# A change to a kernel

A Trainium2 kernel in Tile for eight cores. Each change is traced through the code before it is run; then its result is given, and at the end why.

## The inputs

From the reference program:

~~~python
D_MODEL = 1024
BATCH = 1
SEQ = 256
DEPTH = 2
GRID_W = 64
CTX_LEN = 256
N_EVEN = (DEPTH + 1) // 2
N_ODD = DEPTH // 2
EPS = 1e-6
A_CH = D_MODEL // 2
CONV_K = 31
B_CH = D_MODEL // 2
B_HEADS = 8
B_HD = B_CH // B_HEADS
CHUNK = 128
IN_E = 2 * A_CH + 2 * B_CH
QK_NOPE = 128
QK_ROPE = 64
V_HD = 128
MLA_HEADS = D_MODEL // V_HD
Q_RANK = 384
KV_RANK = 256
IN_O = Q_RANK + KV_RANK + QK_ROPE
ROPE_AXIS = QK_ROPE // 2
ROPE_FREQS = ROPE_AXIS // 2
ROPE_BASE = 10000.0
Q_BLOCK = 128
ATTN_SCALE = (QK_NOPE + QK_ROPE) ** -0.5
D_FF = 2816
N_EXPERTS = 8
TOP_K = 2
D_EXPERT = 3584
kernel_name = 'hybrid_conv_gmlp_mla_moe_dit'
_drawn_inputs = setup_float32
def setup_float32(seed: int = 0) -> dict:
    key = jax.random.key(0)
    ks = iter(jax.random.split(key, 64))
    def nrm(shape, s=1.0):
        return jax.random.normal(next(ks), shape, jnp.float32) * s
    def gain(shape):
        return 1.0 + nrm(shape, 0.02)
    D = D_MODEL
    return {
        'x': nrm((BATCH, SEQ, D)),
        'c': nrm((BATCH, D)),
        'ctx': nrm((BATCH, CTX_LEN, D)),
        'c_ctx': nrm((D,)),
        'w_ada': nrm((DEPTH, D, 6 * D), 0.5 * D ** -0.5),
        'b_ada': nrm((DEPTH, 6 * D), 0.02),
        'norm_g': gain((DEPTH, 2, D)),
        'e_w_in': nrm((N_EVEN, D, IN_E), D ** -0.5),
        'e_conv_w': nrm((N_EVEN, CONV_K, A_CH), CONV_K ** -0.5),
        'e_conv_b': nrm((N_EVEN, A_CH), 0.02),
        'e_ln_a_g': gain((N_EVEN, A_CH)),
        'e_ln_a_b': nrm((N_EVEN, A_CH), 0.02),
        'e_ln_v_g': gain((N_EVEN, B_CH)),
        'e_ln_v_b': nrm((N_EVEN, B_CH), 0.02),
        'e_w_s': nrm((N_EVEN, B_HEADS, CHUNK, CHUNK), CHUNK ** -0.5),
        'e_b_s': gain((N_EVEN, B_HEADS, CHUNK)),
        'e_w_out': nrm((N_EVEN, A_CH + B_CH, D), (A_CH + B_CH) ** -0.5),
        'e_ffn_w1': nrm((N_EVEN, D, D_FF), D ** -0.5),
        'e_ffn_w3': nrm((N_EVEN, D, D_FF), D ** -0.5),
        'e_ffn_w2': nrm((N_EVEN, D_FF, D), D_FF ** -0.5),
        'o_w_in': nrm((N_ODD, D, IN_O), D ** -0.5),
        'o_g_q': gain((N_ODD, Q_RANK)),
        'o_g_kv': gain((N_ODD, KV_RANK)),
        'o_w_uq': nrm((N_ODD, Q_RANK, MLA_HEADS * (QK_NOPE + QK_ROPE)), Q_RANK ** -0.5),
        'o_w_ukv': nrm((N_ODD, KV_RANK, MLA_HEADS * (QK_NOPE + V_HD)), KV_RANK ** -0.5),
        'o_w_o': nrm((N_ODD, MLA_HEADS * V_HD, D), (MLA_HEADS * V_HD) ** -0.5),
        'o_router': nrm((N_ODD, D, N_EXPERTS), D ** -0.5),
        'o_exp_w1': nrm((N_ODD, N_EXPERTS, D, D_EXPERT), D ** -0.5),
        'o_exp_w3': nrm((N_ODD, N_EXPERTS, D, D_EXPERT), D ** -0.5),
        'o_exp_w2': nrm((N_ODD, N_EXPERTS, D_EXPERT, D), D_EXPERT ** -0.5),
        'final_g': gain((D,)),
    }
def setup_float32(seed=0):
    import zlib
    import numpy as np
    out = dict(_drawn_inputs(seed))
    spreads = {}
    factors = {'ctx': 2.992,
     'norm_g': 3.029,
     'e_conv_b': 8.0,
     'e_ln_a_g': 22.596,
     'e_ln_a_b': 25.029,
     'e_ln_v_g': 8.0,
     'e_ln_v_b': 8.0,
     'e_b_s': 8.0,
     'o_g_q': 8.0,
     'o_g_kv': 8.0,
     'final_g': 19.71}
    for name, (base, spread) in spreads.items():
        noise = np.random.default_rng([zlib.crc32(name.encode()), seed]).standard_normal(out[name].shape)
        drawn = base * np.exp(spread * noise) if base else spread * noise
        out[name] = __import__('jax').numpy.asarray(drawn.astype(out[name].dtype))
    for name, factor in factors.items():
        out[name] = (out[name] * factor).astype(out[name].dtype)
    return out
def setup_inputs():
    return {k: jnp.asarray(v).astype(jnp.bfloat16) for k, v in setup_float32(0).items()}
~~~

## The kernel

This version passes the check below. Parts that the changes do not touch are left out, as marked.

~~~python
import numpy as np
import ml_dtypes
import concourse.bass as bass
from concourse import mybir
from concourse.dve_ops import TENSOR_MUL_SAT
FP = mybir.dt.float32
BF = mybir.dt.bfloat16
F16 = mybir.dt.float16
I32 = mybir.dt.int32
U32 = mybir.dt.uint32
A = mybir.AluOpType
AF = mybir.ActivationFunctionType
AX = mybir.AxisListType.X
EPS = 1e-6
ALL8 = ("core_a", "core_b", "hbm")
def input_shard_spec():
    s = {}
    s["x"] = (None, ALL8, None)
    s["ctx"] = (None, ALL8, None)
    s["c"] = (None, ALL8)
    s["c_ctx"] = (ALL8,)
    s["w_ada"] = (None, ALL8, None)
    s["e_conv_w"] = (None, None, ALL8)
    for n in ("e_conv_b", "e_ln_v_g", "e_ln_v_b"):
        s[n] = (None, ALL8)
    s["e_w_s"] = (None, ALL8, None, None)
    s["e_b_s"] = (None, ALL8, None)
    for n in ("e_ffn_w1", "e_ffn_w3", "o_w_uq", "o_w_ukv"):
        s[n] = (None, None, ALL8)
    s["e_ffn_w2"] = (None, ALL8, None)
    s["o_exp_w1"] = (None, None, None, ALL8)
    s["o_exp_w3"] = (None, None, None, ALL8)
    s["o_exp_w2"] = (None, None, ALL8, None)
    s["final_g"] = (ALL8,)
    return s
def _consts():
# ... lines 37 to 41 left out
    bf[:, 384:512] = 1.0
    for b in range(4):
        for i in range(16):
# ... lines 45 to 51 stand in the diff
    ang = np.stack([row[:, None] * inv, col[:, None] * inv], 1)
    C = np.cos(ang)
    S = np.sin(ang)
# ... lines 55 to 64 left out
def kernel(tc, ins, outs, dbg=None):
    with tc.sbuf_pool(name="com", bufs=1) as com, tc.sbuf_pool(name="sm", bufs=1) as sm, \
            tc.sbuf_pool(name="X", bufs=1) as X:
        _body(tc, ins, outs, com, sm, X, dbg)
def _body(tc, ins, outs, com, sm, X, dbg):
    pp_c = tc.psum_pool(name="ps", bufs=8)
    pp = pp_c.__enter__()
    nc = tc.nc
    V, S, T, G, Q = nc.vector, nc.scalar, nc.tensor, nc.gpsimd, nc.sync
    if dbg is None:
# ... lines 75 to 91 stand in the diff
    rE1 = com.tile([128, 8, 128], FP, name="rE1")
    rSt = com.tile([128, 8, 8], FP, name="rSt")
    HT = com.tile([128, 8, 512], F16, name="HT")
    HT2 = HT
    recA = com.tile([128, 8, 32], F16, name="recA")
    L = com.tile([128, 8, 64], F16, name="L")
# ... lines 98 to 101 left out
    RT = com.tile([128, 2, 18], FP, name="RT")
    recY = recF[:].bitcast(BF).rearrange("p b c -> p (b c)").rearrange("p (R f) -> p R f", R=8)
    H = HT[:].rearrange("p R f -> p (R f)")[:, 0:2048].rearrange("p (a c) -> p a c", a=2)
# ... lines 105 to 119 stand in the diff
    kt_t = nc.inline_tensor(kt_d, name="ckt")
# ... lines 121 to 169 stand in the diff
        if e % 2 == 0:
            o13, o2 = base, base + 14336
        else:
            o13, o2 = base + 6144, base
        wt = ex[("t", e // 2)] if e % 2 else X.tile([128, 1024], BF, name=f"ext{e}", offset=XS[s] + 20480)
        ex[("t", e // 2)] = wt
        w13 = X.tile([128, 8, 2, 448], BF, name=f"ex13_{e}", offset=o13)
# ... lines 177 to 191 stand in the diff
    grow = sm.tile([5, 128], BF, name="grow")
    with tc.collective(replica_groups=GRP, sems=15,
                       shared_outs=[t[:] for t in (rE0, rE1, rSt, HT, recA, L, recF, recL, recO, recX, RT, rZ)]) as cc:
        sems = list(cc.sems)
        def bcast(dsts, srcs, pat, **kw):
            s = sems.pop(0)
            n = 0
            for d, m in zip(dsts, srcs):
                n += cc.remote_dma_broadcast_einops(d, m, remote_sem=s, **kw, **pat)
            cc.wait_inc(s, n, acquire=list(dsts))
        AGP = dict(repeat="R p f -> S p R f")
# ... lines 203 to 219 stand in the diff
        for t in range(16):
            T.matmul(pa[:, 2 * t:2 * t + 2], wada[:, 0, t * 128:t * 128 + 128], scT[:], start=True, stop=True)
        sE0 = sm.tile([128, 32], FP, name="sE0")
        V.tensor_copy(sE0[:], pa[:])
        bcast([rE0[:]], [sE0[:]], AGP)
        ada0 = sm.tile([128, 2, 8, 2], FP, name="ada0")
        V.tensor_reduce(ada0[:].rearrange("p v k w -> p (v k w)"), rE0[:].rearrange("p R t -> p t R"), axis=AX, op=A.add)
        def mod_tables(tag, src, l, vs, n):
            t0 = sm.tile([128, 8, 2], FP, name=f"mt{tag}")
            Gm = sm.tile([128, 4, 2, 2], FP, name=f"mg{tag}")
            Sh = sm.tile([128, 4, 2, 2], FP, name=f"ms{tag}")
            bc = lambda ap: ap.unsqueeze(2).broadcast_to([128, 8, 2])
            V.tensor_tensor(t0[:], src(vs[1]), bc(bada[:, l, vs[1], :]), op=A.add)
            V.scalar_tensor_tensor(Gm[:].rearrange("p kk g w -> p g kk w"), t0[:].rearrange("p (g kk) w -> p g kk w", g=2), 1.0,
                                   bc(ng[:, l, n, :]).rearrange("p (g kk) w -> p g kk w", g=2), op0=A.add, op1=A.mult) if False else None
            V.tensor_scalar_add(t0[:], t0[:], 1.0)
            V.tensor_tensor(Gm[:].rearrange("p kk g w -> p g kk w"), t0[:].rearrange("p (g kk) w -> p g kk w", g=2),
                            bc(ng[:, l, n, :]).rearrange("p (g kk) w -> p g kk w", g=2), op=A.mult)
            V.tensor_tensor(Sh[:].rearrange("p kk g w -> p g kk w"), src(vs[0]).rearrange("p (g kk) w -> p g kk w", g=2),
                            bc(bada[:, l, vs[0], :]).rearrange("p (g kk) w -> p g kk w", g=2), op=A.add)
            return Gm, Sh
        def rstd_of(xin, tag):
            junk = X.tile([128, 512], BF, name=f"junk{tag}", offset=XW + 14336)
            ss = sm.tile([128, 1], FP, name=f"ss{tag}")
# ... lines 244 to 252 stand in the diff
            V.tensor_scalar_mul(xn[:], xin, rs[:])
            pt = PS([128, 1024], F16)
            for kk in range(4):
                T.transpose(pt[:, kk * 128:kk * 128 + 128], xn[:, kk * 128:kk * 128 + 128], idh[:])
            hm = X.tile([128, 512], FP, name=f"hm{tag}", offset=XW + 16384)
            pay = X.tile([128, 512], F16, name=f"pay{tag}", offset=XW + 18432)
            b32 = lambda t: t[:].rearrange("p kk g w -> p (kk g w)").unsqueeze(2).broadcast_to([128, 16, 32])
            v3 = lambda ap: ap.rearrange("p (t l) -> p t l", l=32)
            V.tensor_tensor(v3(hm[:]), v3(pt[:, 0:512]), b32(Gm), op=A.mult)
            V.tensor_tensor(v3(pay[:]), v3(hm[:]), b32(Sh), op=A.add)
            return pay
# ... lines 264 to 270 stand in the diff
        for k in range(31):
            V.tensor_scalar_mul(diag[:, k, :], ident, mph[:, k:k + 1])
        HTv = HT[:].rearrange("p R (kk g w l) -> p kk g w R l", kk=4, g=2, w=2)
        apad = X.tile([128, 288], F16, name="apad", offset=XW + 19456)
        V.memset(apad[:], 0.0)
        def chan(q):
# ... lines 277 to 283 stand in the diff
        th = X.tile([128, 256], FP, name="th", offset=XW + 21568)
        S.activation(th[:], psg[:], AF.Tanh, scale=0.5)
        psa = chan(0)
        V.scalar_tensor_tensor(apad[:, 15:271], th[:], 1.0, psa[:], op0=A.add, op1=A.mult)
        psv = PS([128, 4, 64])
        for w in range(2):
# ... lines 290 to 296 stand in the diff
        S.activation(gv[:], psv[:], AF.Gelu_apprx_tanh)
        st = sm.tile([128, 8], FP, name="st")
        V.tensor_tensor(gv2[:], gv[:], gv[:], op=A.mult)
        V.tensor_reduce(st[:, 0:4], gv[:], axis=AX, op=A.add)
        V.tensor_reduce(st[:, 4:8], gv2[:], axis=AX, op=A.add)
        bcast([rSt[:]], [st[:]], AGP)
# ... lines 303 to 305 left out
        psc = PS([128, 256])
# ... lines 307 to 309 left out
        V.tensor_scalar_add(ac[:].rearrange("p S l -> p (S l)"), psc[:], mp[:, 31:32])
        A2A = dict(rearrange="R p S f -> S p R f")
        bcast([recA[:]], [ac[:]], A2A)
        sst = sm.tile([128, 8], FP, name="sst")
        V.tensor_reduce(sst[:], rSt[:].rearrange("p R t -> p t R"), axis=AX, op=A.add)
        V.tensor_scalar_mul(sst[:], sst[:], 1.0 / 512)
# ... lines 316 to 322 stand in the diff
        V.tensor_tensor(gv[:], gv[:], bc4(sst[:, 0:4]), op=A.subtract)
        V.tensor_tensor(gv[:], gv[:], bc4(rv[:]), op=A.mult)
        V.tensor_tensor(gv[:], gv[:], lb(0), op=A.mult)
        V.tensor_tensor(vh[:], gv[:], lb(1), op=A.add)
        pss = PS([128, 2, 128])
        for w in range(2):
            for a in range(2):
                T.matmul(pss[w * 64:w * 64 + 64, a, :], vh[:, w * 2 + a, :], wsT[:], start=True, stop=True)
        bo = X.tile([128, 8, 32], F16, name="bo", offset=XW + 24128)
        V.tensor_tensor(gv2[:].rearrange("p a c -> p (a c)").rearrange("p (a c) -> p a c", a=2), pss[:],
# ... lines 333 to 383 stand in the diff
            V.tensor_copy(hi[:], cols)
            V.tensor_tensor(lo[:], cols, hi[:], op=A.subtract)
# ... lines 386 to 393 stand in the diff
                for i in range(2):
                    T.matmul(ps[g * 64:g * 64 + 64, kk * 128:kk * 128 + 128], exps[i][:, 2 * k:2 * k + 2, :], ident,
                             start=(i == 0), stop=(i == 1))
            out = sm.tile([128, 512], FP, name=f"rb{tag}", tag="rbout", bufs=3)
            S.copy(out[:], ps[:])
            return out
        def cols2(tag, src, bias):
            t = sm.tile([128, 8, 2], FP, name=f"cl{tag}")
            if len(src.shape) == 2:
                src = src.unsqueeze(2).broadcast_to([128, 8, 2])
# ... lines 404 to 418 stand in the diff
                T.matmul(psx[g * 64:g * 64 + 64, :], L[:, R, :], wout[:, R, g * 512:g * 512 + 512], start=(R == 0), stop=(R == 7))
        x1 = sm.tile([128, 512], FP, name="x1", tag="xr", bufs=2)
        tm = X.tile([128, 512], FP, name="tm1", offset=XW + 16384)
# ... lines 422 to 441 stand in the diff
            p1, p3 = PS([128, 512]), PS([128, 512])
            for ps, wf in ((p1, wf1), (p3, wf3)):
                for k in range(8):
                    c0 = ((k % 4) * 2 + k // 4) * 64
                    T.matmul(ps[0:M, :].rearrange("p (R l) -> p R l", R=8), wf[:, k, m * 128:m * 128 + M], HT2[:, :, c0:c0 + 64],
                             start=(k == 0), stop=(k == 7))
            sl = X.tile([128, 512], F16, name=f"sl{m}", offset=XW + 20544)
            S.activation(sl[0:M], p1[0:M], AF.Silu)
            gt = X.tile([128, 4, 8, 16], F16, name=f"gt{m}", offset=XS[2] + 33792 + m * 1024)
            v4 = lambda t: t[0:M].rearrange("p (R b i) -> p R b i", R=8, b=4)
            V.tensor_tensor(gt[0:M].rearrange("p b R i -> p R b i"), v4(sl), v4(p3), op=A.mult)
            gts.append(gt)
        yf = X.tile([128, 4, 1024], F16, name="yf", offset=XS[2])
        for b in range(4):
            for hh in range(2):
                ps = PS([128, 512])
                for m in range(3):
                    M = 128 if m < 2 else 96
                    T.matmul(ps[:], gts[m][0:M, b], wf2[0:M, m, hh * 512:hh * 512 + 512], start=(m == 0), stop=(m == 2))
                (V.tensor_copy if hh else S.copy)(yf[:, b, hh * 512:hh * 512 + 512], ps[:])
        s = sems.pop(0)
        n = 0
        for b in range(4):
            n += cc.remote_dma_broadcast_einops(recF[:, b, :], yf[:, b, :], remote_sem=s, rearrange="R (S i) c -> S (R i) c")
        cc.wait_inc(s, n, acquire=[recF[:]])
        psx = PS([128, 512])
# ... lines 468 to 470 left out
        x2 = sm.tile([128, 512], FP, name="x2", tag="xr", bufs=2)
        tm = X.tile([128, 512], FP, name="tm2", offset=XW + 16384)
# ... lines 473 to 480 stand in the diff
        gl = sm.tile([128, 5], FP, name="gl")
        V.tensor_copy(gl[:], pt[:, 0:5])
        wuqh = X.tile([128, 3, 192], F16, name="wuqh", offset=XS[2] + 38912)
        wukvh = X.tile([128, 2, 256], F16, name="wukvh", offset=XS[2] + 40064)
        wrot = X.tile([128, 3, 64], F16, name="wrot", offset=XS[2] + 41088)
        for k in range(3):
            V.tensor_scalar_mul(wuqh[:, k, :], wuq[:, k, :], gl[:, k:k + 1])
        for k in range(2):
            V.tensor_scalar_mul(wukvh[:, k, :], wukv[:, k, :], gl[:, 3 + k:4 + k])
# ... lines 490 to 493 left out
        pay = norm_T(x2[:], "n2", Gm2, Sh2)
        psq = PS([128, 512])
        for k in range(8):
            c0 = ((k % 4) * 2 + k // 4) * 64
            T.matmul(psq[0:64, 0:384], pay[:, c0:c0 + 64], owin[:, k, 0:384], start=(k == 0), stop=(k == 7))
            T.matmul(psq[64:128, 0:320], pay[:, c0:c0 + 64], owin[:, k, 384:704], start=(k == 0), stop=(k == 7))
        junk = X.tile([128, 512], BF, name="junkq", offset=XW + 14336)
        ssq = sm.tile([128, 1], FP, name="ssq")
# ... lines 502 to 509 stand in the diff
        V.tensor_scalar_mul(qn[64:128, 0:256], psq[64:128, 0:256], rq[64:128])
        r1 = X.tile([128, 64], FP, name="r1", offset=XW + 16384)
        r2 = X.tile([128, 64], FP, name="r2", offset=XW + 16640)
        kp = psq[64:128, 256:320]
        V.tensor_tensor(r1[64:128], kp, ktab[64:128, 0:64], op=A.mult)
        h4 = lambda ap: ap.rearrange("p (x h f) -> p x h f", x=2, h=2)
        for h in range(2):
            V.tensor_tensor(h4(r2[64:128])[:, :, h, :], h4(kp)[:, :, 1 - h, :], h4(ktab[64:128, 64:128])[:, :, h, :], op=A.mult)
        V.tensor_tensor(qn[64:128, 256:320], r1[64:128], r2[64:128], op=A.add)
        pt = PS([128, 1024], F16)
        pl = X.tile([128, 288], F16, name="pl", offset=XW + 16896)
        for k in range(3):
            T.transpose(pt[:, k * 128:k * 128 + 128], qn[:, k * 128:k * 128 + 128], idh[:])
        ptv = pt[:, 0:384].rearrange("p (k l) -> p k l", k=3)
# ... lines 524 to 529 stand in the diff
        psr = PS([128, 256])
        r8 = lambda ap: ap.rearrange("p (R l) -> p R l", R=8)
# ... lines 532 to 541 left out
        V.tensor_tensor(qr1[0:64], psr[0:64], cf[0:64, 256:512], op=A.mult)
        V.tensor_tensor(qr2[0:64], psr[64:128], cf[64:128, 256:512], op=A.mult)
        V.tensor_tensor(qr[0:64], qr1[0:64], qr2[0:64], op=A.add)
        psk = PS([128, 512])
# ... lines 546 to 549 left out
        psv = PS([128, 4, 128])
        for t in range(4):
            for k in range(2):
                for j in range(2):
                    T.matmul(psv[j * 64:j * 64 + 64, t, :], rl[:, 2 * t + j, 96 + k * 64:160 + k * 64], wukvh[:, k, 128:256], start=(k == 0), stop=(k == 1))
        vv = X.tile([128, 4, 128], F16, name="vv", offset=XW + 21632)
        S.copy(vv[:], psv[:])
        scale = 192.0 ** -0.5
        PT = X.tile([128, 2, 4, 128], F16, name="PT", offset=XW + 18048)
        for qb in range(2):
            ps = PS([128, 512])
            T.matmul(ps[:], qT[:, qb * 128:qb * 128 + 128], kT[:], start=True, stop=False)
            T.matmul(r8(ps[:]), qr[0:64, qb * 128:qb * 128 + 128], rl[0:64, :, 224:288], start=False, stop=True)
            mx = sm.tile([128, 1], FP, name=f"mx{qb}")
            V.reduce_max(mx[:], ps[:], axis=AX)
# ... lines 565 to 567 left out
            S.activation(Pm[:], ps[:], AF.Exp, bias=mx[:], scale=scale, accum_out=sm_[:])
# ... lines 569 to 571 left out
            pt = PS([128, 1024], F16)
            for t in range(4):
                T.transpose(pt[:, t * 128:t * 128 + 128], Pm[:, t * 128:t * 128 + 128], idh[:])
            (V.tensor_copy if qb == 0 else S.copy)(PT[:, qb], pt[:, 0:512].rearrange("p (t q) -> p t q", t=4))
        pso = PS([128, 256])
# ... lines 577 to 581 left out
        bcast([recO[:]], [oT[:]], A2A)
        psx = PS([128, 512])
        V.memset(psx[:], 0.0)
        for R in range(8):
            for g in range(2):
                T.matmul(psx[g * 64:g * 64 + 32, :], recO[:, R, :], wo[:, R, g * 512:g * 512 + 512], start=(R == 0), stop=(R == 7))
        x3 = sm.tile([128, 512], FP, name="x3", tag="xr", bufs=2)
        tm = X.tile([128, 512], FP, name="tm3", offset=XW + 16384)
        V.tensor_tensor(tm[:], psx[:], gate12[:], op=A.mult)
        V.tensor_tensor(x3[:], tm[:], x2[:], op=A.add)
        dbg("x3", x3)
        load_expert(5, 2)
        rs = rstd_of(x3[:], "n3")
        h2 = sm.tile([128, 512], FP, name="h2", tag="rbout", bufs=3)
        V.scalar_tensor_tensor(h2[:], x3[:], rs[:], G14[:], op0=A.mult, op1=A.mult)
# ... lines 597 to 608 left out
        for k in range(8):
            c0 = (k % 4) * 128 + (k // 4) * 64
# ... lines 611 to 678 left out
        with tc.manual_schedule(engines={mybir.EngineType.PE, mybir.EngineType.Activation, mybir.EngineType.DVE}):
# ... lines 680 to 698 left out
            def gather(e):
                xs[e] = X.tile([128, 8, 256], BF, name=f"xs{e}", offset=XW + (e % 2) * 4096)
                for j in range(2):
                    ps = gdt[j]
# ... lines 703 to 714 left out
            def up(e):
                w13 = ex[e][0][:].rearrange("p k w c -> p k (w c)")
                ps = pm.tile([128, 8, 256], FP, name="up", tag="up", bufs=1)
# ... lines 718 to 735 left out
            def down(e):
                _, w2, wt = ex[e]
                for j in range(2):
                    ps = gdt[j]
                    for c in range(4):
                        c0 = (4 * j + c) * 128
                        for m in range(4):
                            lh = w2[:, m, c0:c0 + 128] if m < 3 else wt[:, c0:c0 + 128]
                            T.matmul(d(ps[:, c, :], T, e), lh, d(gz[e % 2][:, m, :], T, e), start=(m == 0), stop=(m == 3))
                    if j == 0:
                        V.tensor_copy(yT[:, 0:4, bass.ds(offs["V"][e], 256)], ps[:])
                    else:
                        S.copy(yT[:, 4:8, bass.ds(offs["S"][e], 256)], ps[:])
# ... lines 749 to 761 left out
        PS = lambda shape, dt=FP: pp2.tile(shape, dt, name="c", tag="c")
# ... lines 763 to 766 left out
        for a in range(2):
            V.tensor_scalar(Sg[:, a, :], iot[:], s12[:, 0, a:a + 1], RT[:, a, 16:17], op0=A.is_equal, op1=A.mult)
            V.tensor_scalar(sgt[:], iot[:], s12[:, 1, a:a + 1], RT[:, a, 17:18], op0=A.is_equal, op1=A.mult)
            V.tensor_tensor(Sg[:, a, :], Sg[:, a, :], sgt[:], op=A.add)
        SgT = X.tile([128, 4, 2, 128], BF, name="SgT", offset=XW + 4096)
        pt = PS([128, 1024], BF)
        for b in range(4):
            for a in range(2):
                T.transpose(pt[:, (b * 2 + a) * 128:(b * 2 + a) * 128 + 128], Sg[:, a, b * 128:b * 128 + 128], ident)
        V.tensor_copy(SgT[:].rearrange("p b a t -> p (b a t)"), pt[:])
        gsel = sm.tile([128, 1], FP, name="gsel")
        V.tensor_copy(gsel[:], gate15[:, bass.ds(pid, 1)])
# ... lines 779 to 781 left out
        V.tensor_tensor(glo[:], gsel[:], ghi[:], op=A.subtract)
        psg = PS([128, 128])
        for i, gg in enumerate((ghi, glo)):
            gx = X.tile([128, 128], BF, name=f"gx{i}", offset=XW + 3072 + i * 256)
            V.tensor_copy(gx[:], gg[:].broadcast_to([128, 128]))
            T.matmul(psg[:], gx[:], ident, start=(i == 0), stop=(i == 1))
# ... lines 788 to 790 left out
        psy = PS([128, 4, 128])
        for b in range(4):
            for R in range(8):
                T.matmul(psy[:, b, :], recY[:, R, b * 128:b * 128 + 128], ident, start=(R == 0), stop=(R == 7))
        ysb = X.tile([128, 4, 128], BF, name="ysb", offset=XW + 6144)
        V.tensor_copy(ysb[:], psy[:])
        psc = PS([128, 2, 128])
# ... lines 798 to 801 left out
        V.tensor_tensor(xf[:], psc[:], gbc[:].unsqueeze(1).broadcast_to([128, 2, 128]), op=A.mult)
        V.tensor_tensor(xf[:], xf[:], recX[:], op=A.add)
        xg = X.tile([128, 2, 128], BF, name="xg", offset=XW)
        V.tensor_tensor(xg[:], xf[:], fgb[:].unsqueeze(1).broadcast_to([128, 2, 128]), op=A.mult)
# ... lines 806 to 808 left out
            S.activation(fj[:], xf[:, a, :], AF.Square, accum_out=fs[:, a:a + 1])
        recZ = recL[:].bitcast(BF)[:, :, 0:256]
# ... lines 811 to 818 stand in the diff
            o = outs[0][0].rearrange("(R a i) c -> a R i c", a=2, i=16)[a]
            (Q if a else S).dma_start(out=o.rearrange("R i c -> (R i) c") if False else o, in_=oz[:, a].rearrange("p R c -> p (R c)"))
    pp2_c.__exit__(None, None, None)
~~~

## The check

Each version is built for the chip and then run in the instruction-level simulator with its race detector on. The run must end, and the outputs must be finite and agree with the reference within bounds. A version can fail by a data race, a semaphore race, a deadlock, NaN or inf, wrong values, a read of memory that it has not written, or a refusal by the build. The simulator fills memory that was never written with NaN and refuses most reads of bytes that still belong to an earlier tile. Tile gives a tile its slot at its first write; tiles of one tag take their slots in the order in which the code first writes them, while other ready work may be reordered; a deadlock over slots is found when the kernel is built.

## Change 1, to the kernel above

~~~diff
--- before.py
+++ after.py
@@ -45,7 +45,7 @@
             bf[np.arange(8) * 16 + i, 512 + b * 64 + b * 16 + i] = 1.0
     f = np.zeros((128, 1024), np.float32)
     f[:, 0:128] = np.eye(128)
-    f[:, 128:256] = (p[:, None] % 64 == p[None, :] % 64) / 1024.0
+    f[:, 128:256] = (p[:, None] % 64 == p[None, :] % 64) / -2048.0
     n = np.arange(256)
     inv = 10000.0 ** (-np.arange(16) / 16.0)
     row, col = n // 64, n % 64
@@ -75,17 +75,28 @@
         dbg = lambda n, ap: None
     pid = nc.partition_id()
     PS = lambda shape, dt=FP: pp.tile(shape, dt, name="b", tag="b")
-    def rsqrt(x, n, tag):
-        sh = sm.tile([128, n], I32, name=f"rs_i{tag}")
+    MAGIC = float(0x5F376908 - (1 << 30) - (1 << 22))
+    def rsqrt_h(h, n, tag):
         y = sm.tile([128, n], FP, name=f"rs_y{tag}")
         w = sm.tile([128, n], FP, name=f"rs_w{tag}")
-        V.tensor_single_scalar(sh[:], x.bitcast(I32), 1, op=A.logical_shift_right)
-        V.tensor_scalar(y[:].bitcast(I32), sh[:], -1.0, float(0x5F376908), op0=A.mult, op1=A.add)
+        V.tensor_scalar(y[:].bitcast(I32), h.bitcast(I32), -0.5, MAGIC, op0=A.mult, op1=A.add)
         for c in (1.50087896, 1.50000057):
-            V.tensor_tensor(w[:], y[:], y[:], op=A.mult)
-            V.scalar_tensor_tensor(w[:], w[:], -0.5, x, op0=A.mult, op1=A.mult)
-            V.scalar_tensor_tensor(y[:], w[:], c, y[:], op0=A.add, op1=A.mult)
+            if n == 1:
+                V.tensor_scalar(w[:], y[:], y[:], h, op0=A.mult, op1=A.mult)
+                V.tensor_scalar(y[:], w[:], c, y[:], op0=A.add, op1=A.mult)
+            else:
+                V.tensor_tensor(w[:], y[:], y[:], op=A.mult)
+                V.tensor_tensor(w[:], w[:], h, op=A.mult)
+                V.scalar_tensor_tensor(y[:], w[:], c, y[:], op0=A.add, op1=A.mult)
         return y
+    hist = []
+    def bulk(out, in_, depth=3):
+        dd = Q.dma_start(out=out, in_=in_)
+        if len(hist) >= depth:
+            tc.add_manual_dep(dd.ins, hist[-depth].ins.name,
+                              mybir.DependencyInfo(mybir.DependencyClass.Sync, mybir.DependencyReason.DATA), reason="bulk depth")
+        hist.append(dd)
+        return dd
     XS = (0, 43008, 86016)
     XW = 129024
     rE0 = com.tile([128, 8, 32], FP, name="rE0")
@@ -105,15 +116,9 @@
     rZ = com.tile([128, 8, 2], FP, name="rZ")
     GRP = [list(range(8))]
     xT = sm.tile([128, 512], BF, name="xT")
-    for g in range(2):
-        Q.dma_start(out=xT[g * 64:g * 64 + 32, :], in_=ins["x"][0, :, g * 512:g * 512 + 512])
-        S.dma_start(out=xT[g * 64 + 32:g * 64 + 64, :], in_=ins["ctx"][0, :, g * 512:g * 512 + 512])
     cT = sm.tile([128, 2], BF, name="cT")
-    Q.dma_start(out=cT[:, 0:1], in_=ins["c"][0:1, :].rearrange("o p -> p o"))
-    S.dma_start(out=cT[:, 1:2], in_=ins["c_ctx"][:].rearrange("(p o) -> p o", o=1))
     wada = X.tile([128, 2, 6144], BF, name="wada", offset=XS[1])
     wa_src = ins["w_ada"].rearrange("l p n -> p l n")
-    Q.dma_start(out=wada[:, 0, 0:2048], in_=wa_src[:, 0, 0:2048])
     cbf_d, cf_d, kt_d = _consts()
     cb_t = nc.inline_tensor(cbf_d, name="cbf")
     cf_t = nc.inline_tensor(cf_d, name="cff")
@@ -121,49 +126,50 @@
     cb = sm.tile([128, 768], BF, name="cb")
     cf = sm.tile([128, 512], FP, name="cf")
     ktab = sm.tile([128, 128], FP, name="ktab")
+    prow = sm.tile([128, 128], BF, name="prow")
+    mrow = sm.tile([48, 128], BF, name="mrow")
+    Q.dma_start(out=cT[:, 0:1], in_=ins["c"][0:1, :].rearrange("o p -> p o"))
+    S.dma_start(out=cT[:, 1:2], in_=ins["c_ctx"][:].rearrange("(p o) -> p o", o=1))
+    Q.dma_start(out=wada[:, 0, 0:1024], in_=wa_src[:, 0, 0:1024])
+    S.dma_start(out=xT[0:32, :], in_=ins["x"][0, :, 0:512])
+    Q.dma_start(out=wada[:, 0, 1024:2048], in_=wa_src[:, 0, 1024:2048])
+    S.dma_start(out=xT[64:96, :], in_=ins["x"][0, :, 512:1024])
+    Q.dma_start(out=xT[32:64, :], in_=ins["ctx"][0, :, 0:512])
+    S.dma_start(out=xT[96:128, :], in_=ins["ctx"][0, :, 512:1024])
     Q.dma_start(out=cb[:], in_=cb_t[:, :])
     S.dma_start(out=cf[:], in_=cf_t[:, :])
+    S.dma_start(out=prow[0:96, :], in_=ins["b_ada"].rearrange("l (v p) -> (l v) p", p=128))
+    Q.dma_start(out=prow[96:128, :], in_=ins["norm_g"].rearrange("l n (k p) -> (l n k) p", p=128))
     ident, bdiag, tri, ones, sel = cb[:, 0:128], cb[:, 128:256], cb[:, 256:384], cb[:, 384:512], cb[:, 512:768]
     idh = sm.tile([128, 128], F16, name="idh")
-    nc.vector.tensor_copy(idh[:], ident)
     identf, J64 = cf[:, 0:128], cf[:, 128:256]
-    prow = sm.tile([128, 128], BF, name="prow")
-    S.dma_start(out=prow[0:96, :], in_=ins["b_ada"].rearrange("l (v p) -> (l v) p", p=128))
-    S.dma_start(out=prow[96:128, :], in_=ins["norm_g"].rearrange("l n (k p) -> (l n k) p", p=128))
-    mrow = sm.tile([48, 128], BF, name="mrow")
-    for w in range(2):
-        cs = slice(w * 64, w * 64 + 64)
-        S.dma_start(out=mrow[0:31, cs], in_=ins["e_conv_w"][0])
-        S.dma_start(out=mrow[31:32, cs], in_=ins["e_conv_b"][:, :])
-        S.dma_start(out=mrow[32:40, cs], in_=ins["e_ln_a_g"].rearrange("o (R c) -> (o R) c", c=64))
-        S.dma_start(out=mrow[40:48, cs], in_=ins["e_ln_a_b"].rearrange("o (R c) -> (o R) c", c=64))
-    win = X.tile([128, 4, 2, 4, 64], BF, name="win", offset=XS[1] + 24576)
+    win = X.tile([128, 8, 4, 64], BF, name="win", offset=XS[1] + 24576)
+    wsr = sm.tile([128, 128], BF, name="wsr")
+    lvg = sm.tile([128, 2, 64], BF, name="lvg")
+    bsb = sm.tile([128, 128], BF, name="bsb")
     for q in (1, 0, 3, 2):
-        for g in range(2):
-            Q.dma_start(out=win[:, :, g, q, :],
-                        in_=ins["e_w_in"][0, g * 512:(g + 1) * 512, bass.ds(pid * 64 + q * 512, 64)].rearrange("(k p) c -> p k c", p=128))
-    wsr = sm.tile([128, 128], BF, name="wsr")
+        bulk(win[:, :, q, :], ins["e_w_in"][0, :, bass.ds(pid * 64 + q * 512, 64)].rearrange("(k p) c -> p k c", p=128))
+    Q.dma_start(out=mrow[0:31, 0:64], in_=ins["e_conv_w"][0])
+    Q.dma_start(out=mrow[31:32, 0:64], in_=ins["e_conv_b"][:, :])
+    Q.dma_start(out=mrow[32:40, 0:64], in_=ins["e_ln_a_g"].rearrange("o (R c) -> (o R) c", c=64))
+    Q.dma_start(out=mrow[40:48, 0:64], in_=ins["e_ln_a_b"].rearrange("o (R c) -> (o R) c", c=64))
     Q.dma_start(out=wsr[:], in_=ins["e_w_s"][0, 0])
-    lvg = sm.tile([128, 2, 64], BF, name="lvg")
-    G.dma_start(out=lvg[:, 0, :], in_=ins["e_ln_v_g"][0:1, :].broadcast_to([128, 64]))
-    G.dma_start(out=lvg[:, 1, :], in_=ins["e_ln_v_b"][0:1, :].broadcast_to([128, 64]))
-    bsb = sm.tile([128, 128], BF, name="bsb")
-    G.dma_start(out=bsb[:], in_=ins["e_b_s"][0, 0:1, :].broadcast_to([128, 128]))
-    Q.dma_start(out=wada[:, 0, 2048:6144], in_=wa_src[:, 0, 2048:6144])
-    Q.dma_start(out=wada[:, 1, 0:3072], in_=wa_src[:, 1, 0:3072])
-    Q.dma_start(out=wada[:, 1, 3072:6144], in_=wa_src[:, 1, 3072:6144])
+    for l, c0 in ((0, 2048), (0, 4096), (1, 0), (1, 2048), (1, 4096)):
+        bulk(wada[:, l, c0:c0 + 2048], wa_src[:, l, c0:c0 + 2048])
     wout = X.tile([128, 8, 1024], BF, name="wout", offset=XS[2])
     for hh in range(2):
         for q in range(2):
-            Q.dma_start(out=wout[q * 64:q * 64 + 64, hh * 4:hh * 4 + 4, :],
-                        in_=ins["e_w_out"][0, q * 512 + hh * 256:q * 512 + hh * 256 + 256, :].rearrange("(R c) n -> c R n", c=64))
+            bulk(wout[q * 64:q * 64 + 64, hh * 4:hh * 4 + 4, :],
+                 ins["e_w_out"][0, q * 512 + hh * 256:q * 512 + hh * 256 + 256, :].rearrange("(R c) n -> c R n", c=64))
     wf1 = X.tile([128, 8, 352], BF, name="wf1", offset=XS[2] + 16384)
     wf3 = X.tile([128, 8, 352], BF, name="wf3", offset=XS[2] + 22016)
     wf2 = X.tile([128, 3, 1024], BF, name="wf2", offset=XS[2] + 27648)
-    Q.dma_start(out=wf1[:], in_=ins["e_ffn_w1"][0].rearrange("(k p) c -> p k c", p=128))
-    Q.dma_start(out=wf3[:], in_=ins["e_ffn_w3"][0].rearrange("(k p) c -> p k c", p=128))
-    Q.dma_start(out=wf2[:, 0:2, :], in_=ins["e_ffn_w2"][0, 0:256, :].rearrange("(k p) c -> p k c", p=128))
-    Q.dma_start(out=wf2[0:96, 2, :], in_=ins["e_ffn_w2"][0, 256:352, :])
+    for hh in range(2):
+        ks = slice(hh * 4, hh * 4 + 4)
+        bulk(wf1[:, ks], ins["e_ffn_w1"][0, hh * 512:hh * 512 + 512].rearrange("(k p) c -> p k c", p=128))
+        bulk(wf3[:, ks], ins["e_ffn_w3"][0, hh * 512:hh * 512 + 512].rearrange("(k p) c -> p k c", p=128))
+    bulk(wf2[:, 0:2, :], ins["e_ffn_w2"][0, 0:256, :].rearrange("(k p) c -> p k c", p=128))
+    bulk(wf2[0:96, 2, :], ins["e_ffn_w2"][0, 256:352, :])
     ex = {}
     def load_expert(e, s):
         base = XS[s] + (e % 2) * 22528
@@ -177,15 +183,15 @@
         w2 = X.tile([128, 3, 1024], BF, name=f"ex2_{e}", offset=o2)
         for hf in range(2):
             for j, n in enumerate(("o_exp_w1", "o_exp_w3")):
-                Q.dma_start(out=w13[:, hf * 4:hf * 4 + 4, j ^ (e % 2), :],
-                            in_=ins[n][0, e, hf * 512:hf * 512 + 512, :].rearrange("(k p) c -> p k c", p=128))
-        Q.dma_start(out=w2[:], in_=ins["o_exp_w2"][0, e, 0:384, :].rearrange("(j p) c -> p j c", p=128))
+                bulk(w13[:, hf * 4:hf * 4 + 4, j ^ (e % 2), :],
+                     ins[n][0, e, hf * 512:hf * 512 + 512, :].rearrange("(k p) c -> p k c", p=128))
+        bulk(w2[:, 0:2], ins["o_exp_w2"][0, e, 0:256, :].rearrange("(j p) c -> p j c", p=128))
+        bulk(w2[:, 2], ins["o_exp_w2"][0, e, 256:384, :])
         if e % 2 == 0:
             for j in range(2):
-                Q.dma_start(out=wt[j * 64:j * 64 + 64, :], in_=ins["o_exp_w2"][0, e + j, 384:448, :])
+                bulk(wt[j * 64:j * 64 + 64, :], ins["o_exp_w2"][0, e + j, 384:448, :])
         ex[e] = (w13, w2, wt)
     load_expert(0, 0)
-    load_expert(1, 0)
     owin = X.tile([128, 8, 704], BF, name="owin", offset=XW)
     wuq = X.tile([128, 3, 192], BF, name="wuq", offset=XW + 11264)
     wukv = X.tile([128, 2, 256], BF, name="wukv", offset=XW + 12416)
@@ -203,17 +209,11 @@
         AGT = dict(repeat="R (a i) c -> S (R i) a c", sizes=dict(a=2, i=16))
         pt = PS([128, 1024], BF)
         T.transpose(pt[:, 0:128], prow[:], ident)
+        V.tensor_copy(idh[:], ident)
         parT = sm.tile([128, 128], FP, name="parT")
         V.tensor_copy(parT[:], pt[:, 0:128])
         bada = parT[:, 0:96].rearrange("p (l v k) -> p l v k", l=2, v=6)
         ng = parT[:, 96:128].rearrange("p (l n k) -> p l n k", l=2, n=2)
-        pt = PS([128, 1024], BF)
-        T.transpose(pt[:, 0:48], mrow[:], ident[0:48, 0:48])
-        mp = sm.tile([128, 48], FP, name="mp")
-        V.tensor_copy(mp[:], pt[:, 0:48])
-        T.transpose(pt[:, 128:256], wsr[:], ident)
-        wsT = sm.tile([128, 128], BF, name="wsT")
-        V.tensor_copy(wsT[:], pt[:, 128:256])
         scT = sm.tile([128, 2], F16, name="scT")
         S.activation(scT[:], cT[:], AF.Silu)
         pa = PS([128, 32])
@@ -244,9 +244,9 @@
             S.activation(junk[:], xin, AF.Square, accum_out=ss[:])
             p1 = PS([128, 1])
             T.matmul(p1[:], J64, ss[:], start=True, stop=True)
-            ms = sm.tile([128, 1], FP, name=f"msq{tag}")
-            V.tensor_scalar_add(ms[:], p1[:], EPS)
-            return rsqrt(ms[:], 1, tag)
+            hh = sm.tile([128, 1], FP, name=f"msq{tag}")
+            V.tensor_scalar_add(hh[:], p1[:], -0.5 * EPS)
+            return rsqrt_h(hh[:], 1, tag)
         def norm_T(xin, tag, Gm, Sh):
             rs = rstd_of(xin, tag)
             xn = X.tile([128, 512], F16, name=f"xn{tag}", offset=XW + 15360)
@@ -264,7 +264,34 @@
         Gm0, Sh0 = mod_tables("0", lambda v: ada0[:, v], 0, (0, 1), 0)
         pay = norm_T(xT[:], "n0", Gm0, Sh0)
         bcast([HT[:]], [pay[:]], AGP)
+        pt = PS([128, 1024], BF)
+        V.tensor_copy(mrow[:, 64:128], mrow[:, 0:64])
+        T.transpose(pt[:, 0:48], mrow[:], ident[0:48, 0:48])
+        mp = sm.tile([128, 48], FP, name="mp")
+        V.tensor_copy(mp[:], pt[:, 0:48])
+        T.transpose(pt[:, 128:256], wsr[:], ident)
+        wsT = sm.tile([128, 128], BF, name="wsT")
+        V.tensor_copy(wsT[:], pt[:, 128:256])
+        G.dma_start(out=lvg[:, 0, :], in_=ins["e_ln_v_g"][0:1, :].broadcast_to([128, 64]))
+        G.dma_start(out=lvg[:, 1, :], in_=ins["e_ln_v_b"][0:1, :].broadcast_to([128, 64]))
+        G.dma_start(out=bsb[:], in_=ins["e_b_s"][0, 0:1, :].broadcast_to([128, 128]))
         dbg("HT", HT)
+        pa = PS([128, 128])
+        for v in range(2, 6):
+            for k in range(8):
+                t = (v - 2) * 8 + k
+                T.matmul(pa[:, 2 * t:2 * t + 2], wada[:, 0, (v * 8 + k) * 128:(v * 8 + k + 1) * 128], scT[:], start=True, stop=True)
+        for v in range(2):
+            for k in range(8):
+                t = 32 + v * 8 + k
+                T.matmul(pa[:, 2 * t:2 * t + 2], wada[:, 1, (v * 8 + k) * 128:(v * 8 + k + 1) * 128], scT[:], start=True, stop=True)
+        for v in range(2, 6):
+            for k in range(8):
+                t = 96 + (v - 2) * 8 + k
+                T.matmul(pa[:, t:t + 1], wada[:, 1, (v * 8 + k) * 128:(v * 8 + k + 1) * 128], scT[:, 0:1], start=True, stop=True)
+        sE1 = sm.tile([128, 128], FP, name="sE1")
+        V.tensor_copy(sE1[:], pa[:])
+        bcast([rE1[:]], [sE1[:]], AGP)
         diag = X.tile([128, 31, 128], BF, name="diag", offset=XS[1] + 28672)
         mph = sm.tile([128, 32], FP, name="mph")
         V.tensor_scalar_mul(mph[:, 0:31], mp[:, 0:31], 0.5)
@@ -277,7 +304,7 @@
             ps = PS([128, 256])
             for k in range(8):
                 for w in range(2):
-                    T.matmul(ps[w * 64:w * 64 + 64, :].rearrange("p (R l) -> p R l", R=8), win[:, k % 4, k // 4, q, :],
+                    T.matmul(ps[w * 64:w * 64 + 64, :].rearrange("p (R l) -> p R l", R=8), win[:, k, q, :],
                              HTv[:, k % 4, k // 4, w], start=(k == 0), stop=(k == 7))
             return ps
         psg = chan(1)
@@ -290,7 +317,7 @@
             for a in range(2):
                 for k in range(8):
                     for j in range(4):
-                        T.matmul(psv[j * 32:j * 32 + 32, w * 2 + a, :], HTv[:, k % 4, k // 4, w, a * 4 + j, :], win[:, k % 4, k // 4, 3, :],
+                        T.matmul(psv[j * 32:j * 32 + 32, w * 2 + a, :], HTv[:, k % 4, k // 4, w, a * 4 + j, :], win[:, k, 3, :],
                                  start=(k == 0), stop=(k == 7), tile_position=(0, j * 32))
         gv = X.tile([128, 4, 64], FP, name="gv", offset=XW + 20544)
         gv2 = X.tile([128, 4, 64], FP, name="gv2", offset=XW + 21568)
@@ -316,7 +343,8 @@
         m2 = sm.tile([128, 4], FP, name="m2v")
         V.tensor_tensor(m2[:], sst[:, 0:4], sst[:, 0:4], op=A.mult)
         V.scalar_tensor_tensor(m2[:], sst[:, 4:8], EPS, m2[:], op0=A.add, op1=A.subtract)
-        rv = rsqrt(m2[:], 4, "v")
+        V.tensor_scalar_mul(m2[:], m2[:], -0.5)
+        rv = rsqrt_h(m2[:], 4, "v")
         bc4 = lambda ap: ap.unsqueeze(2).broadcast_to([128, 4, 64])
         lb = lambda i: lvg[:, i:i + 1, :].broadcast_to([128, 4, 64])
         vh = X.tile([128, 4, 64], F16, name="vh", offset=XW + 23616)
@@ -333,51 +361,11 @@
                         bsb[:].unsqueeze(1).broadcast_to([128, 2, 128]), op=A.add)
         V.tensor_tensor(bo[:].rearrange("p S l -> p (S l)"), gv2[:].rearrange("p a c -> p (a c)"), gu[:], op=A.mult)
         bcast([L[64:128, :, 0:32], L[64:128, :, 32:64]], [bo[0:64], bo[64:128]], A2A)
-        sqA = X.tile([128, 8, 32], BF, name="sqA", offset=XW + 22592)
-        V.tensor_tensor(sqA[:], recA[:], recA[:], op=A.mult)
-        psm = PS([128, 2, 32])
-        for R in range(8):
-            T.matmul(psm[:, 0, :], bdiag, recA[:, R, :], start=(R == 0), stop=(R == 7))
-        for R in range(8):
-            T.matmul(psm[:, 1, :], bdiag, sqA[:, R, :], start=(R == 0), stop=(R == 7))
-        mu = sm.tile([128, 32], FP, name="mu")
-        va = sm.tile([128, 32], FP, name="va")
-        V.tensor_copy(mu[:], psm[:, 0, :])
-        V.tensor_tensor(va[:], mu[:], mu[:], op=A.mult)
-        V.scalar_tensor_tensor(va[:], psm[:, 1, :], EPS, va[:], op0=A.add, op1=A.subtract)
-        ra = rsqrt(va[:], 32, "a")
-        ah = X.tile([128, 8, 32], FP, name="ah", offset=XW + 20544)
-        bR = lambda t: t[:].unsqueeze(1).broadcast_to([128, 8, 32])
-        V.tensor_tensor(ah[:], recA[:], bR(mu), op=A.subtract)
-        V.tensor_tensor(ah[:], ah[:], bR(ra), op=A.mult)
-        V.tensor_tensor(ah[:], ah[:], mp[:, 32:40].unsqueeze(2).broadcast_to([128, 8, 32]), op=A.mult)
-        V.tensor_tensor(ah[:], ah[:], mp[:, 40:48].unsqueeze(2).broadcast_to([128, 8, 32]), op=A.add)
-        for w in range(2):
-            S.activation(L[0:64, :, w * 32:w * 32 + 32], ah[w * 64:w * 64 + 64], AF.Silu)
-        dbg("L", L)
-        pa = PS([128, 128])
-        for v in range(2, 6):
-            for k in range(8):
-                t = (v - 2) * 8 + k
-                T.matmul(pa[:, 2 * t:2 * t + 2], wada[:, 0, (v * 8 + k) * 128:(v * 8 + k + 1) * 128], scT[:], start=True, stop=True)
-        for v in range(2):
-            for k in range(8):
-                t = 32 + v * 8 + k
-                T.matmul(pa[:, 2 * t:2 * t + 2], wada[:, 1, (v * 8 + k) * 128:(v * 8 + k + 1) * 128], scT[:], start=True, stop=True)
-        for v in range(2, 6):
-            for k in range(8):
-                t = 96 + (v - 2) * 8 + k
-                T.matmul(pa[:, t:t + 1], wada[:, 1, (v * 8 + k) * 128:(v * 8 + k + 1) * 128], scT[:, 0:1], start=True, stop=True)
-        sE1 = sm.tile([128, 128], FP, name="sE1")
-        V.tensor_copy(sE1[:], pa[:])
-        bcast([rE1[:]], [sE1[:]], AGP)
         ada1 = sm.tile([128, 128], FP, name="ada1")
         V.tensor_reduce(ada1[:], rE1[:].rearrange("p R t -> p t R"), axis=AX, op=A.add)
         aL0 = ada1[:, 0:64].rearrange("p (v k w) -> p v k w", v=4, w=2)
         aL1 = ada1[:, 64:96].rearrange("p (v k w) -> p v k w", v=2, w=2)
         aL1x = ada1[:, 96:128].rearrange("p (v k) -> p v k", v=4)
-        Gm1, Sh1 = mod_tables("1", lambda v: aL0[:, v - 2], 0, (3, 4), 1)
-        Gm2, Sh2 = mod_tables("2", lambda v: aL1[:, v], 1, (0, 1), 0)
         def row_bcast(tag, cols):
             hi = sm.tile([128, 8, 2], BF, name=f"rbh{tag}")
             lo = sm.tile([128, 8, 2], BF, name=f"rbl{tag}")
@@ -386,8 +374,9 @@
             ps = PS([128, 512])
             exps = []
             for i, h in enumerate((hi, lo)):
-                ex_ = X.tile([128, 16, 32], BF, name=f"rbe{tag}{i}", offset=XS[1] + 28672 + i * 1024)
-                V.tensor_copy(ex_[:], h[:].rearrange("p k w -> p (k w)").unsqueeze(2).broadcast_to([128, 16, 32]))
+                sl_ = ("abcde".index(tag) % 2) * 4 + i * 2
+                ex_ = rE1[:, sl_:sl_ + 2, :].bitcast(BF).rearrange("p s c -> p (s c)").rearrange("p (t l) -> p t l", l=32)
+                V.tensor_copy(ex_, h[:].rearrange("p k w -> p (k w)").unsqueeze(2).broadcast_to([128, 16, 32]))
                 exps.append(ex_)
             for k in range(8):
                 g, kk = k // 4, k % 4
@@ -404,15 +393,30 @@
             V.tensor_tensor(t[:], src, bias.unsqueeze(2).broadcast_to([128, 8, 2]), op=A.add)
             return t
         gate02 = row_bcast("a", cols2("a", aL0[:, 0], bada[:, 0, 2])[:])
-        gate05 = row_bcast("b", cols2("b", aL0[:, 3], bada[:, 0, 5])[:])
-        gate12 = row_bcast("c", cols2("c", aL1x[:, 0], bada[:, 1, 2])[:])
-        sh13 = row_bcast("d", cols2("d", aL1x[:, 1], bada[:, 1, 3])[:])
-        t14 = cols2("e", aL1x[:, 2], bada[:, 1, 4])
-        V.tensor_scalar_add(t14[:], t14[:], 1.0)
-        V.tensor_tensor(t14[:], t14[:], ng[:, 1, 1, :].unsqueeze(2).broadcast_to([128, 8, 2]), op=A.mult)
-        G14 = row_bcast("e", t14[:])
-        gate15 = sm.tile([128, 8], FP, name="gate15")
-        V.tensor_tensor(gate15[:], aL1x[:, 3], bada[:, 1, 5], op=A.add)
+        sqA = X.tile([128, 8, 32], BF, name="sqA", offset=XW + 22592)
+        V.tensor_tensor(sqA[:], recA[:], recA[:], op=A.mult)
+        psm = PS([128, 2, 32])
+        for R in range(8):
+            T.matmul(psm[:, 0, :], bdiag, recA[:, R, :], start=(R == 0), stop=(R == 7))
+        for R in range(8):
+            T.matmul(psm[:, 1, :], bdiag, sqA[:, R, :], start=(R == 0), stop=(R == 7))
+        mu = sm.tile([128, 32], FP, name="mu")
+        va = sm.tile([128, 32], FP, name="va")
+        V.tensor_copy(mu[:], psm[:, 0, :])
+        V.tensor_tensor(va[:], mu[:], mu[:], op=A.mult)
+        V.scalar_tensor_tensor(va[:], psm[:, 1, :], EPS, va[:], op0=A.add, op1=A.subtract)
+        V.tensor_scalar_mul(va[:], va[:], -0.5)
+        ra = rsqrt_h(va[:], 32, "a")
+        ah = X.tile([128, 8, 32], FP, name="ah", offset=XW + 20544)
+        bR = lambda t: t[:].unsqueeze(1).broadcast_to([128, 8, 32])
+        V.tensor_tensor(ah[:], recA[:], bR(mu), op=A.subtract)
+        V.tensor_tensor(ah[:], ah[:], bR(ra), op=A.mult)
+        V.tensor_tensor(ah[:], ah[:], mp[:, 32:40].unsqueeze(2).broadcast_to([128, 8, 32]), op=A.mult)
+        V.tensor_tensor(ah[:], ah[:], mp[:, 40:48].unsqueeze(2).broadcast_to([128, 8, 32]), op=A.add)
+        for w in range(2):
+            S.activation(L[0:64, :, w * 32:w * 32 + 32], ah[w * 64:w * 64 + 64], AF.Silu)
+        dbg("L", L)
+        Gm1, Sh1 = mod_tables("1", lambda v: aL0[:, v - 2], 0, (3, 4), 1)
         psx = PS([128, 512])
         for R in range(8):
             for g in range(2):
@@ -422,20 +426,24 @@
         V.tensor_tensor(tm[:], psx[:], gate02[:], op=A.mult)
         V.tensor_tensor(x1[:], tm[:], xT[:], op=A.add)
         dbg("x1", x1)
+        load_expert(1, 0)
+        for hh in range(2):
+            bulk(owin[:, hh * 4:hh * 4 + 4], ins["o_w_in"][0, hh * 512:hh * 512 + 512].rearrange("(k p) c -> p k c", p=128))
+        bulk(wuq[:], ins["o_w_uq"][0].rearrange("(k p) c -> p k c", p=128))
+        bulk(wukv[:], ins["o_w_ukv"][0].rearrange("(k p) c -> p k c", p=128))
         load_expert(2, 1)
         load_expert(3, 1)
-        Q.dma_start(out=owin[:], in_=ins["o_w_in"][0].rearrange("(k p) c -> p k c", p=128))
-        Q.dma_start(out=wuq[:], in_=ins["o_w_uq"][0].rearrange("(k p) c -> p k c", p=128))
-        Q.dma_start(out=wukv[:], in_=ins["o_w_ukv"][0].rearrange("(k p) c -> p k c", p=128))
-        Q.dma_start(out=grow[0:3, :], in_=ins["o_g_q"].rearrange("o (k p) -> (o k) p", p=128))
-        Q.dma_start(out=grow[3:5, :], in_=ins["o_g_kv"].rearrange("o (k p) -> (o k) p", p=128))
-        Q.dma_start(out=ktab[64:128, :], in_=kt_t[bass.ds(pid * 64, 64), :])
+        G.dma_start(out=grow[0:3, :], in_=ins["o_g_q"].rearrange("o (k p) -> (o k) p", p=128))
+        G.dma_start(out=grow[3:5, :], in_=ins["o_g_kv"].rearrange("o (k p) -> (o k) p", p=128))
+        G.dma_start(out=ktab[64:128, :], in_=kt_t[bass.ds(pid * 64, 64), :])
         fgb = sm.tile([128, 128], BF, name="fgb")
         G.dma_start(out=fgb[:], in_=ins["final_g"].rearrange("(o c) -> o c", o=1).broadcast_to([128, 128]))
         rout = sm.tile([128, 8, 8], BF, name="rout")
         G.dma_start(out=rout[:], in_=ins["o_router"][0].rearrange("(k p) e -> p k e", p=128))
         pay = norm_T(x1[:], "n1", Gm1, Sh1)
         bcast([HT2[:]], [pay[:]], AGP)
+        gate05 = row_bcast("b", cols2("b", aL0[:, 3], bada[:, 0, 5])[:])
+        Gm2, Sh2 = mod_tables("2", lambda v: aL1[:, v], 1, (0, 1), 0)
         gts = []
         for m in range(3):
             M = 128 if m < 2 else 96
@@ -473,8 +481,10 @@
         V.tensor_tensor(tm[:], psx[:], gate05[:], op=A.mult)
         V.tensor_tensor(x2[:], tm[:], x1[:], op=A.add)
         dbg("x2", x2)
+        gate12 = row_bcast("c", cols2("c", aL1x[:, 0], bada[:, 1, 2])[:])
         wo = X.tile([128, 8, 1024], BF, name="wo", offset=XS[2] + 22528)
-        Q.dma_start(out=wo[:], in_=ins["o_w_o"][0].rearrange("(k p) c -> p k c", p=128))
+        for hh in range(4):
+            bulk(wo[:, hh * 2:hh * 2 + 2], ins["o_w_o"][0, hh * 256:hh * 256 + 256].rearrange("(k p) c -> p k c", p=128))
         load_expert(4, 2)
         pt = PS([128, 1024], BF)
         T.transpose(pt[:, 0:5], grow[:], ident[0:5, 0:5])
@@ -502,8 +512,8 @@
         S.activation(junk[0:64, 0:384], psq[0:64, 0:384], AF.Square, scale=384 ** -0.5, accum_out=ssq[0:64])
         S.activation(junk[64:128, 0:256], psq[64:128, 0:256], AF.Square, scale=256 ** -0.5, accum_out=ssq[64:128])
         msq = sm.tile([128, 1], FP, name="msqq")
-        V.tensor_scalar_add(msq[:], ssq[:], EPS)
-        rq = rsqrt(msq[:], 1, "q")
+        V.tensor_scalar(msq[:], ssq[:], EPS, -0.5, op0=A.add, op1=A.mult)
+        rq = rsqrt_h(msq[:], 1, "q")
         qn = X.tile([128, 384], F16, name="qn", offset=XW + 15360)
         V.memset(qn[64:128, 320:384], 0.0)
         V.tensor_scalar_mul(qn[0:64, :], psq[0:64, 0:384], rq[0:64])
@@ -524,6 +534,13 @@
         V.tensor_copy(pl[:, 0:96].rearrange("p (k l) -> p k l", k=3), ptv[:, :, 0:32])
         S.copy(pl[:, 96:288].rearrange("p (k l) -> p k l", k=3), ptv[:, :, 64:128])
         bcast([recL[:]], [pl[:]], AGP)
+        sh13 = row_bcast("d", cols2("d", aL1x[:, 1], bada[:, 1, 3])[:])
+        t14 = cols2("e", aL1x[:, 2], bada[:, 1, 4])
+        V.tensor_scalar_add(t14[:], t14[:], 1.0)
+        V.tensor_tensor(t14[:], t14[:], ng[:, 1, 1, :].unsqueeze(2).broadcast_to([128, 8, 2]), op=A.mult)
+        G14 = row_bcast("e", t14[:])
+        gate15 = sm.tile([128, 8], FP, name="gate15")
+        V.tensor_tensor(gate15[:], aL1x[:, 3], bada[:, 1, 5], op=A.add)
         dbg("recL", recL)
         rl = recL[:]
         psn = PS([128, 256])
@@ -811,8 +828,8 @@
         bcast([recZ, rZ[:]], [xg[:].rearrange("p a c -> p (a c)"), fs[:]], AGP)
         fsum = sm.tile([128, 2], FP, name="fsum")
         V.tensor_reduce(fsum[:], rZ[:].rearrange("p R a -> p a R"), axis=AX, op=A.add)
-        V.tensor_scalar(fsum[:], fsum[:], 1.0 / 1024, EPS, op0=A.mult, op1=A.add)
-        rf = rsqrt(fsum[:], 2, "f")
+        V.tensor_scalar(fsum[:], fsum[:], -0.5 / 1024, -0.5 * EPS, op0=A.mult, op1=A.add)
+        rf = rsqrt_h(fsum[:], 2, "f")
         oz = X.tile([128, 2, 8, 128], BF, name="oz", offset=XW + 8192)
         for a in range(2):
             V.tensor_scalar_mul(oz[:, a], recZ[:, :, a * 128:a * 128 + 128], rf[:, a:a + 1])
~~~

### Trace

1. The hunks, in the diff's order.
 - `_consts`: `J64` scale goes from 1/1024 to -1/2048.
 - `rsqrt` becomes `rsqrt_h`, taking h = -x/2; `MAGIC` is new; the `sh` tile goes.
 - `bulk` with `hist`: manual edges, depth 3.
 - Prologue DMAs are reordered; `win` becomes `[128, 8, 4, 64]`; `mrow` loads only columns 0:64; `wada`, `wf1`, `wf3`, `w2` are split.
 - `load_expert` uses `bulk`; `load_expert(1, 0)` moves after `x1`.
 - `idh`, `mp`, `wsT`, `lvg`, `bsb` and the `pa`/`sE1`/`rE1` broadcast move.
 - `rstd_of`, `m2`, `va`, `msq` and `fsum` feed -x/2.
 - `row_bcast` scratch moves from `X` tiles to slices of `rE1`; gates are built later (tag "rbout", 3 slots).
 - `grow` and `ktab` load through `G`; `wo` and `owin` are split.

2. Does the bit trick hold for a negative input? The int32 pattern of -x/2 equals bits(x) - 2^23 - 2^31. Times -0.5 this is -bits(x)/2 + 2^22 + 2^30. `MAGIC` is 0x5F376908 - 2^30 - 2^22, so the sum is 0x5F376908 - bits(x)/2, the old seed. The Trainium skill states that VectorE converts integers to fp32, exact only below 2^24. Magnitudes near 2^30 therefore round by tens of units against a mantissa of 2^23 units, and two Newton steps absorb that.

3. Newton: w = y·y·h with h = -x/2, then `(w + c) * y`, as before. For n == 1, `V.tensor_scalar(w[:], y[:], y[:], h, ...)` has two `[128,1]` fp32 pointer scalars, one dtype, which the page on scalar operands requires. The next line mixes an immediate with pointer `y[:]`, and writes `y` in place at one element per partition. Nothing there is illegal.

4. Are all callers scaled? In `rstd_of`, two partitions of 512 squares sum to 1024 values, and 1024/-2048 gives -mean/2; `-0.5 * EPS` is added. `m2` and `va` get `tensor_scalar_mul(..., -0.5)`. `msq` is (ssq + EPS)·-0.5. `fsum` uses -0.5/1024 and -0.5·EPS. All five agree.

5. `win`: the old index `[k % 4, k // 4]` held row (k//4)·512 + (k%4)·128 + p = k·128 + p. The new source `"(k p) c -> p k c"` puts the same row at k. k = 0, 5, 7 give rows 0, 640, 896 both ways. Bytes stay 4096, ending at XS[1]+28672, where `diag` starts.

6. Is every byte of the split loads written? `wada` l=0: 0:1024, 1024:2048, 2048:4096, 4096:6144; l=1: three times 2048. `xT`: rows 0:32 and 64:96 from `x`, 32:64 and 96:128 from `ctx`, as the old g loop. `mrow`: rows 0:31, 31, 32:40, 40:48 in columns 0:64, then `V.tensor_copy(mrow[:, 64:128], mrow[:, 0:64])` precedes the transpose. `w2[:, 0:2]` plus `w2[:, 2]` cover rows 0:384. `wo` covers k pairs 0, 2, 4, 6. No hole appears.

7. Moved definitions. `idh` is written before `norm_T` reads it; `mp` before `mph`; `wsT`, `lvg`, `bsb` before the spatial part; `Gm1` and `gate02` before `x1` and its norm; `gate05` and `Gm2` before `x2` and "n2"; `gate12`, `sh13`, `G14`, `gate15` before x3, `h2`, `gsel`. `ext0` is set by `load_expert(0, 0)` before expert 1 asks for it.

8. Can `rE1` scratch collide? Tag "a" takes slices 0:2 and 2:4, "b" 4:6 and 6:8, "c" and "e" as "a", "d" as "b". A slice pair is 2·128·4 = 1024 bytes, or 512 bf16, which fits 16×32. The scratch write follows `ada1`'s reduce on VectorE, and Tile tracks the WAR and the later TensorE reads on this tile. Remote writers: the only printed broadcast to `rE1` is `bcast([rE1[:]], [sE1[:]], AGP)`, whose `cc.wait_inc(s, n, acquire=...)` collects the senders before the reduce. A further broadcast in lines 611 to 678 cannot be checked; the name `rE1` occurs in no other printed broadcast.

9. Does moving the `rE1` broadcast drop an ordering for `HT` between its first two sends? The second send's `pay` depends on `x1`, hence on `L`. Each core's `L` share comes from `bo`, made from `gu` and `vh`, and `recA` from `apad`, which read `HT`. Every peer has thus finished its `HT` reads before the second send. `rE1` was not the carrier. `sems.pop(0)` runs the same number of times and in one order on all cores, one semaphore each.

10. "rbout", 3 slots, up to h2: gate02, gate05, gate12, sh13, G14, h2. sh13 takes gate02's slot, read last at `x1`. G14 takes gate05's, read last at `x2`. h2 takes gate12's, read last by `tm3`. At h2 the live tiles are h2, sh13, G14: three. No writer waits on a later reader.

11. PSUM tag "b", 8 slots of one bank each. The new positions add `pt` and `pa` after `HT`'s send; each is evacuated by `V.tensor_copy` at once. `row_bcast`'s `ps` is copied out by `S.copy`. Single-column groups in `pa` each use `start=True` and never accumulate, so cleared bits do no harm.

12. Can `bulk` close a cycle? At call i ≥ 3 the edge joins `dd` to `hist[-3]`, DMA i-3: call 3 to 0, call 10 to 7. The documented form `add_manual_dep(from_inst, to_inst.name, ...)` does not spell out the direction; read as "depends on", every edge points back in program order. Region waits: expert 2 at XS[1] needs `wada`, `win`, `diag` freed, all read before `x1` and by no later bulk-fed work. `wo` at XS[2]+22528 needs `wf3`, `wf2` and `gts` finished, which feed `yf` earlier. Expert 4 needs `yf` and `wf1` gone. All point backwards, and `owin` now precedes experts 2 and 3, which only relaxes its start.

13. Overlaps: removing the `rbe` tiles from XS[1]+28672 frees bytes. Expert 1 spans XS[0]+22528 to +43008, inside XS[0]'s region. `G` loading `ktab` with a `pid` offset stays in DRAM and SBUF; GpSimd's PSUM ban is not touched.

14. Weighing: the arithmetic, layouts, slots and orders close. The riskiest new access is the `rE1` scratch write, closed by `cc.wait_inc(s, n, acquire=list(dsts))` and the reduce into `ada1`. The remaining doubt is the manual edge's direction and the lines left out. The forecast is that the version passes.

Verdict before the run: it passes the check (chance of passing: 79 in 100).

### Result

The version passed the check.

## Why change 1 passed

A near version produced NaN or inf:

~~~text
concourse.bass_interp.WorkerFailure: Worker process crashed during simulation: 1 (exit code 1), 2 (exit code 1), 3 (exit code 1), 4 (exit code 1), 5 (exit code 1), 6 (exit code 1), 7 (exit code 1), 8 (exit code 1)
Worker 1 raised bass_rust.NonfiniteError: b_260 has 3072 nan elements, 50%
(The other workers' errors are in this exception's `raised`, and on stderr.)
~~~

From that version to this one:

~~~diff
--- before.py
+++ after.py
@@ -266,7 +266,7 @@
         bcast([HT[:]], [pay[:]], AGP)
         pt = PS([128, 1024], BF)
+        V.tensor_copy(mrow[:, 64:128], mrow[:, 0:64])
         T.transpose(pt[:, 0:48], mrow[:], ident[0:48, 0:48])
         mp = sm.tile([128, 48], FP, name="mp")
-        V.tensor_copy(mrow[:, 64:128], mrow[:, 0:64])
         V.tensor_copy(mp[:], pt[:, 0:48])
         T.transpose(pt[:, 128:256], wsr[:], ident)
~~~

One place that breaks easily is `mrow`. The old prologue loaded every row into both halves, with `cs = slice(w * 64, w * 64 + 64)`. The changed one loads columns 0:64 only: rows 0:31, 31:32, 32:40 and 40:48. Columns 64:128 then have one writer, `V.tensor_copy(mrow[:, 64:128], mrow[:, 0:64])`, and it stands before `T.transpose(pt[:, 0:48], mrow[:], ident[0:48, 0:48])`.

Tile orders accesses that conflict as the code writes them, so the transpose reads the copied half.

The near version moves that one line below the transpose. The transpose then reads 48 x 64 = 3072 elements that nothing has written, which the simulator fills with NaN. Its output is 128 x 48 = 6144 elements, and partitions 64 to 127 hold 64 x 48 = 3072 of them. The message reports "3072 nan elements, 50%" in `b_260`. The name fits a tile of `PS`, which uses `name="b"`, so it is likely this `pt`.

The deciding rule, that a byte whose value is used later must be written before its first read, since the simulator fills memory that was never written with NaN, comes from the check's statement and the message.

The other new reuse, scratch inside `rE1`, comes after the reduce into `ada1`, and that reduce waits through `acquire=list(dsts)` for the printed broadcast.

The trace in hindsight. The forecast was right. Step 6 decided it: it saw that `mrow` loads only columns 0:64 and that the copy "precedes the transpose". Step 14 nevertheless named the `rE1` scratch as the riskiest access.

False in step 12: "expert 2 at XS[1] needs `wada`, `win`, `diag` freed". Expert 2 spans XS[1] to +22528, all inside `wada`, which ends at +24576. The tail of `wada`, `win` and `diag` lie under expert 3, +22528 to +43008. Those too are read before `x1`, so the finding stands.

False in step 1: "gates are built later" does not hold for `gate02`. Its line stood after `L` was filled and now stands before `sqA`, so it is built earlier; the other gates are built later. Nothing in the verdict rests on it.

Step 12 guessed the direction of the manual edge; the pass settles that the edges make no cycle. Step 8 rested on left-out lines for other broadcasts to `rE1`, and step 9 on the unprinted writer of `gu`; the pass answers both for the simulator only.

To carry over. When a change replaces duplicate loads by one load plus an on-chip copy, check that the copy stands before the first instruction that reads the whole tile.
